# A change to a kernel

A Trainium2 kernel in raw Bass. Each change is traced through the code before it is run; then its result is given, and at the end why.

## The inputs

From the reference program:

~~~python
D_MODEL = 1024
BATCH = 1
SEQ = 256
DEPTH = 1
GRID_W = 64
ATT_HEADS = 8
ATT_KV_HEADS = 2
ATT_HEAD_DIM = 64
ATT_WIDTH = ATT_HEADS * ATT_HEAD_DIM
ATT_KV_WIDTH = ATT_KV_HEADS * ATT_HEAD_DIM
Q_BLOCK = 128
ROPE_THETA = 10000.0
HG_HEADS = 4
HG_DK = 128
HG_DV = 128
HG_WIDTH_K = HG_HEADS * HG_DK
HG_WIDTH_V = HG_HEADS * HG_DV
HG_CHUNK = 64
N_BRANCH = 2
IN_SPLITS = (ATT_WIDTH, ATT_KV_WIDTH, ATT_KV_WIDTH,
             HG_WIDTH_K, HG_WIDTH_K, HG_WIDTH_K, HG_WIDTH_V, HG_WIDTH_V,
             N_BRANCH * D_MODEL)
IN_WIDTH = sum(IN_SPLITS)
PEER_HEADS = 8
PEER_NKEYS = 128
PEER_N_EXPERTS = PEER_NKEYS * PEER_NKEYS
PEER_DKEY = 256
PEER_TOPK = 16
PEER_TOKEN_BLOCK = 128
PLE_DIM = 256
EPS = 1e-6
ATTN_WIDTH = D_MODEL // 2
ATTN_HEAD_DIM = 64
N_ATTN_HEADS = ATTN_WIDTH // ATTN_HEAD_DIM
MLSTM_WIDTH = D_MODEL - ATTN_WIDTH
N_MLSTM_HEADS = 4
MLSTM_HEAD_DIM = MLSTM_WIDTH // N_MLSTM_HEADS
MLSTM_CHUNK = 64
CONV_WIDTH = 4
ATTN_BLOCK = 128
N_MOD = 6
def setup_inputs(seed=0):
    out = dict(first_inputs(seed))
    for name, value in second_inputs(seed + 1).items():
        if name != "x":
            out[name + "_2"] = value
    return out
def setup_inputs(seed=0):
    import zlib
    import numpy as np
    out = dict(_drawn_inputs(seed))
    spreads = {}
    factors = {'norm_mix': 2.936,
     'q_norm': 8.0,
     'k_norm': 8.0,
     'hg_lb_raw': 5.286,
     'hg_out_norm': 3.672,
     'norm_ple': 66.32,
     'g_mix_2': 4.669,
     'b_conv_2': 31.896,
     'b_igate_2': 64.0,
     'q_norm_g_2': 8.0,
     'k_norm_g_2': 8.0,
     'mlstm_norm_g_2': 30.745,
     'g_ffn_2': 12.958,
     'norm_ffn': 3.111}
    for name, (base, spread) in spreads.items():
        noise = np.random.default_rng([zlib.crc32(name.encode()), seed]).standard_normal(out[name].shape)
        drawn = base * np.exp(spread * noise) if base else spread * noise
        out[name] = __import__('jax').numpy.asarray(drawn.astype(out[name].dtype))
    for name, factor in factors.items():
        out[name] = (out[name] * factor).astype(out[name].dtype)
    return out
~~~

## The kernel

This version passes the check below. Parts that the changes do not touch are left out, as marked.

~~~python
from contextlib import ExitStack
import numpy as np
import concourse.bass as bass
from concourse import mybir
F32 = mybir.dt.float32
U32 = mybir.dt.uint32
U8 = mybir.dt.uint8
ALU = mybir.AluOpType
ACT = mybir.ActivationFunctionType
AX = mybir.AxisListType.X
P = 128
S = 256
NB = S // P
D = 1024
KD = D // P
EPS = 1e-6
HD = 64
AH, AKV = 8, 2
# ... lines 19 to 35 left out
W_SLOTS = 3
# ... lines 37 to 43 left out
FF_ORDER = [("P1", "P2", "P5", "P6", "P3", "P7", "P4")] + [("P1", "P5", "P6", "P3", "P7", "P2", "P4")] * 10
DOWN_BANK = {"P1": 7, "P2": 2, "P3": 3, "P5": 4, "P6": 5, "P7": 6, "P4": 0}
DOWN_ORDER = ("P1", "P2", "P3", "P5", "P6", "P7", "P4")
DOWN_LAST = ("P1", "P6", "P5", "P7", "P2", "P3", "P4")
def pairs_of(i):
    return min(4, FC - 4 * i) // 2
def ff_steps(j, product):
    return 7 * j + FF_ORDER[j].index(product) + 1
# ... lines 52 to 64 left out
L_LB = 0
# ... lines 66 to 73 left out
def route_list():
    after = {}
    starts = {(0, 1): 2, (0, 2): 9, (0, 3): 15, (1, 0): 21, (1, 1): 27, (1, 2): 34, (1, 3): 43}
    for (b, q), m in starts.items():
        for piece, step in enumerate((0, 1, 2, 3, 4) if q == 1 and b == 0 else (0, 1, 3, 4, 5)):
            after.setdefault(m + step, []).append((b, q, piece))
    return after
ROUTE_AFTER = route_list()
BEST_AFTER = {m: p[:2] for m, pieces in ROUTE_AFTER.items() for p in pieces if p[2] == 3}
QUERY_FROM = {3: (0, 2), 7: (0, 3), 11: (1, 0), 15: (1, 2), 19: (1, 3)}
LATE_SCORE = 24
SEARCH = [(b, q) for b in range(NB) for q in range(PAIRS)]
SC_SLOT = {(0, 0): 0, (0, 1): 1, (0, 2): 0, (0, 3): 1, (1, 0): 2, (1, 1): 3, (1, 2): 0, (1, 3): 1}
SC_BEFORE = {(0, 2): (0, 0), (0, 3): (0, 1), (1, 2): (0, 2), (1, 3): (0, 3)}
def slot_list():
    first = [1, 4, 5, 3, 2, 6, 7, 0]
    place = first * 3 + [8, 9]
    while len(place) < NB * SLOTS:
        place.append(place[len(place) - RING])
    return place
PLACE = slot_list()
LANDED = [16 * PLACE[:k + 1].count(PLACE[k]) for k in range(NB * SLOTS)]
def tile_list():
    ada = [(f"ada{i}", 4, D, "w_ada", 512 * ADA_PARTS[i], 0) for i in range(12)]
    at, t_in = 0, {}
    for n, w in (("q", 512), ("kv", 256), ("hq", 512), ("hf", 512), ("hb", 512), ("hi", 512), ("hg", 512),
                 ("g0", 512), ("g1", 512), ("g2", 512), ("g3", 512)):
        t_in[n] = ("in_" + n, KD, w, "w_in", 0, at)
        at += w
    t = [t_in[n] for n in ("hf", "hb", "q", "kv", "hq", "hi", "hg")]
    t += [t_in["g0"], t_in["g1"], ada[0], t_in["g2"], ada[1], t_in["g3"]]
    t += [("up_att", 4, D, "w_up_att", 0, 0), ada[2], ada[3]]
    t += [("out1", KD, 512, "w_out", 0, 512)]
    t += [(f"peer_q{i}", KD, 512, "peer_wq", 0, 512 * i) for i in (0, 2, 3)]
    t += [("ple_proj", 2, D, "ple_proj", 0, 0)]
    t += [(f"ple{i}", KD, 512, "ple_gate", 0, 512 * i) for i in range(2)]
    in2 = {n: ("in2_" + n, KD, 512, "w_in_2", 0, 512 * i) for i, n in enumerate(("q", "k", "v", "qm", "km", "vm", "og"))}
    t += [in2["q"], in2["k"], in2["v"], in2["qm"], ada[8], in2["km"], ada[9], in2["vm"], ada[6], in2["og"], ada[7]]
    t += [(f"out2_{i}", KD, 512, "w_out_2", 0, 512 * i) for i in range(2)]
    for i in FF_TILES:
        w = min(512, FF - 512 * i)
        t += [(f"gate{i}", KD, w, "w_gate", 0, 512 * i)]
        if i != 1:
            t += [(f"up{i}", KD, w, "w_up", 0, 512 * i)]
    t += [(f"down{i}", min(4, FC - 4 * i), D, "w_down", 512 * i, 0) for i in range(6)]
    return t
TILES = tile_list()
TILE_NO = {t[0]: n for n, t in enumerate(TILES)}
def product_list():
    def turned(n):
        return [(n, b, h) for b in range(NB) for h in range(2)]
    def half(n, b):
        return [(n, b, h) for h in range(2)]
    def rows(n):
        return [(n, b) for b in range(NB)]
    def cols(n, halves=2):
        return [(n, h) for h in range(halves)]
    def level(n):
        lv = LEVELS - 1 - n
        return [("g_A", lv, i) for i in range(2)]
    p = half("n1T", 0) + half("n1T", 1) + cols("in_hf") + cols("in_hb") + rows("in_q") + rows("in_kv") + cols("in_hq")
    p += [("in_hi", 0), ("a_qT", 0), ("a_qT", 1), ("a_kT",), ("in_hi", 1)]
    p += [("a_S", 0, i, g) for i in range(2) for g in range(2)] + [("in_hg", 0)]
    p += [("a_S", 1, i, g) for i in range(2) for g in range(2)]
    p += [("a_PT", 0, sb, q) for sb in range(NB) for q in range(2)] + [("in_hg", 1), ("a_Y", 0)]
    p += [("a_PT", 1, sb, q) for sb in range(NB) for q in range(2)]
    p += [("g_diag", 0), ("g_diag", 1), ("a_Y", 1)] + level(0)
    for n in range(1, LEVELS):
        i, h = (n - 1) // 2, (n - 1) % 2
        p += [(f"in_g{i}", h)] + level(n)
    p += [("in_g3", 1), ("g_O", 0), ("g_O", 1), ("up_att", 0), ("up_att", 1), ("up_att", 2), ("g_OT", 0), ("g_OT", 1)]
    p += [("up_att", 3), ("up_hg", 0, 0), ("up_hg", 0, 1)]
    p += [("out0", 0), ("out1", 0), ("up_hg", 1, 0)]
    p += half("n2T", 0) + [("peer_q0", 0, 0), ("keys", 0, 0, 0), ("up_hg", 1, 1), ("peer_q0", 0, 1), ("keys", 0, 0, 1)]
    p += [("out0", 1), ("out1", 1), ("peer_q1", 0)] + half("n2T", 1) + [("keys", 0, 1), ("peer_q1", 1)]
    for b, q in QUERY_FROM.values():
        p += [(f"peer_q{q}", b), ("keys", b, q)]
    p += [("keys", 1, 1)]
    p += half("experts", 0)
    p += half("n3T", 0) + [("ple_proj", b, h) for b in range(NB) for h in range(2)] + [("ple0", 0), ("ple1", 0)]
    p += half("n4T", 0) + half("experts", 1)
    p += half("n3T", 1) + [("ple0", 1), ("ple1", 1), ("in2_q", 0), ("in2_k", 0)] + half("n4T", 1)
    p += [("mix_y", 0), ("in2_q", 1), ("in2_k", 1), ("mix_z", 0, 0), ("mix_x", 0, 0)]
# ... lines 157 to 166 left out
PLAN = {name: n for n, name in enumerate(product_list())}
MIX_TILES = ("in2_v",)
MIX_COLS = (False,)
MIX_ORDER = [(0, p) for p in ("P1", "P2", "P6", "P5", "P7", "P3", "P4")]
MIX_STEPS = [n for n in MIX_ORDER if n[1] in ("P1", "P5", "P6", "P7")]
MIX_COPIES = [n for n in MIX_ORDER if n[1] not in ("P2", "P3")]
MIX_ADDS = [(0, "P2"), (0, "P7"), (0, "P3")]
MIX_BANKS = {("mix_y", 0): 6, ("in2_q", 1): 7, ("in2_k", 1): 2, ("mix_z", 0, 0): 0, ("mix_x", 0, 0): 1}
# ... lines 175 to 210 left out
def two_blocks(nc, a, out):
    with ExitStack() as ctx:
# ... lines 213 to 230 left out
        wring = sb("wring", W_SLOTS * TILE)
        ps = ctx.enter_context(nc.psum_tensor("ps", [P, 8, 512], F32))
# ... lines 233 to 290 left out
        cut = at(rows2, D, 512)
# ... lines 292 to 347 left out
        tile_landed = [sem(f"tile_landed{i}") for i in range(W_SLOTS)]
# ... lines 349 to 362 left out
        ms_ready, rstd_ready, h_ready = sem("ms_ready"), sem("rstd_ready"), sem("h_ready")
# ... lines 364 to 382 left out
        mix_summed, mix_in_ready = sem("mix_summed"), sem("mix_in_ready")
# ... lines 384 to 396 left out
        def ff_tile(j):
# ... lines 398 to 401 left out
            slot = TILE_NO[f"{n}{i}"] % W_SLOTS * TILE
# ... lines 403 to 422 left out
        def down_tile(i):
            k = 2 * pairs_of(i)
            slot = TILE_NO[f"down{i}"] % W_SLOTS * TILE
# ... lines 426 to 438 left out
        def wait_ff_tile(eng, j):
# ... lines 440 to 442 left out
            else:
                no = TILE_NO[f"{n}{i}"]
                eng.wait_ge(tile_landed[no % W_SLOTS], 16 * (no // W_SLOTS + 1))
        def mix_tile(t):
            slot = TILE_NO[MIX_TILES[t]] % W_SLOTS * TILE
            return wring[:, slot:slot + TILE].rearrange("p (c n) -> p c n", c=KD)
        def mix_quarter(t, f, k):
            return mix_tile(t)[:, 4 * k:4 * k + 4, f * 256:(f + 1) * 256]
        def mix_sums(n):
            return mix_sum[n].rearrange("p (c w) -> p c w", c=4)
# ... lines 453 to 464 left out
            if t == 3:
                return vm[:, b, 2 * f:2 * f + 2, 0:P]
            return conv_in[t].rearrange("p (c t) -> p c t", c=4)[:, 2 * f:2 * f + 2, b * P:(b + 1) * P]
        def wait_copied(eng, t, product):
            eng.wait_ge(mix_copied, MIX_COPIES.index((t, product)) + 1)
        def wait_added(eng, t, product):
            eng.wait_ge(mix_added, MIX_ADDS.index((t, product)) + 1)
        def wait_step(eng, t, product):
            eng.wait_ge(mix_step, MIX_STEPS.index((t, product)) + 1)
        def wait_chain(eng, t, kind):
            if kind == "y":
                wait_product(eng, "mix_y", t)
            else:
                wait_product(eng, f"mix_{kind}", t, int(MIX_COLS[t]))
        STATS = [(n, b) for n in ("norm0", "a", "g", "norm1") for b in range(NB)]
        STATS += [("norm2", 0), ("norm3", 0), ("norm2", 1), ("norm3", 1)]
        STATS += [(n, b) for n in ("da", "m", "norm4") for b in range(NB)]
        STAT = [{"a": 10, "g": 4, "da": 16, "m": 4}.get(n, 1) for n, _ in STATS]
        STAT_AT = [sum(STAT[:i]) for i in range(len(STAT))]
        A_STAT, G_STAT, DA_STAT, M_STAT = (STATS.index((n, 0)) for n in ("a", "g", "da", "m"))
        GROUPED = [n for n, w in enumerate(STAT) if w > 1]
        def norm_stat(k, b):
            return STATS.index((f"norm{k}", b))
        def stat(t, n):
            return t[:, STAT_AT[n]:STAT_AT[n] + STAT[n]]
        block = ctx.enter_context(nc.Block())
        @block.sync
        def _(sp):
            sp.dma_start(x[:, 0, :], a["x"][0:P, :]).then_inc(x_landed[0], 16)
            sp.dma_start(lane[:, :], a["lane"]).then_inc(lane_landed, 16)
            sp.dma_start(ident, a["const"][:, C_IDENT:C_IDENT + P]).then_inc(ident_landed, 16)
            for n, (name, k, w, src, r0, c0) in enumerate(TILES):
                if name == "out1":
                    wait_product(sp, "g_A", 0, 1)
                    sp.dma_start(subkeys, a["subkeys"]).then_inc(keys_landed, 16)
                    wait_product(sp, "g_O", 1)
                    sp.dma_start(out0_home, a["w_out"].rearrange("(c p) n -> p c n", p=P)[:, :, 0:512])\
                      .then_inc(out0_landed, 16)
                if n >= W_SLOTS:
                    before = TILES[n - W_SLOTS][0]
                    if before.startswith("ada"):
                        sp.wait_ge(ada_made, ADA_ORDER.index(int(before[3:])) + 1)
                    elif before.startswith("down"):
                        sp.wait_ge(down_used, int(before[4:]) + 1)
                    elif before in MIX_TILES:
                        wait_chain(sp, MIX_TILES.index(before), "x")
                    elif before != "up0" and before[:-1] in ("gate", "up"):
                        sp.wait_ge(step_done, 7 * (FF_PRODUCTS.index((before[:-1], int(before[-1]))) + 1))
                    else:
                        sp.wait_ge(product_done, 1 + max(v for p, v in PLAN.items() if p[0] == before))
                if name == "in_g2":
                    wait_product(sp, "a_Y", 1)
                    sp.dma_start(up_hg, a["w_up_hg"].rearrange("(c p) n -> p c n", p=P)).then_inc(up_hg_landed, 16)
                if name == "in2_q":
                    sp.wait_ge(pair_landed[ring_at(LAST_ROW - 2)], LANDED[LAST_ROW - 2])
                slot = n % W_SLOTS * TILE
                if n == 0:
                    t = wring[:, 0:TILE].rearrange("p (c n) -> p c n", c=k)
                    rows_ = a[src][0:D, :].rearrange("(c p) n -> p c n", p=P)[:, :, c0:c0 + w]
                    sp.dma_start(t[:, 0:4], rows_[:, 0:4]).then_inc(first_half, 16)
                    sp.dma_start(t[:, 4:8], rows_[:, 4:8]).then_inc(tile_landed[0], 16)
                    sp.dma_start(x[:, 1, :], a["x"][P:S, :]).then_inc(x_landed[1], 16)
                    continue
                sp.dma_start(wring[:, slot:slot + k * w].rearrange("p (c n) -> p c n", c=k),
                             a[src][r0:r0 + k * P, :].rearrange("(c p) n -> p c n", p=P)[:, :, c0:c0 + w])\
                  .then_inc(tile_landed[n % W_SLOTS], 16)
                if name == "peer_q0":
                    wait_product(sp, "up_att", 3)
                    sp.dma_start(q1_home, a["peer_wq"].rearrange("(c p) n -> p c n", p=P)[:, :, 512:1024])\
                      .then_inc(q1_landed, 16)
                if n == 1:
                    sp.dma_start(gains[:, :], a["gains"]).then_inc(rows_landed, 16)
                    sp.dma_start(const[:, 0:C_IDENT], a["const"][:, 0:C_IDENT]).then_inc(const_landed, 16)
                    sp.dma_start(const[:, C_SEL:C_END], a["const"][:, C_SEL:C_END]).then_inc(const_landed, 16)
                    sp.dma_start(lmask[:, :], a["lmask"]).then_inc(mask_landed, 16)
                    sp.dma_start(c_row[:, :], a["c"].partition_broadcast(P)).then_inc(c_landed, 16)
                if name == "in2_q":
                    wait_product(sp, "experts", NB - 1, 1)
                if name in ("in2_q", "in2_v"):
                    i = 4 if name == "in2_q" else 5
                    if i == 5:
                        sp.wait_ge(ada_made, ADA_ORDER.index(4) + 1)
                    p0 = 512 * ADA_PARTS[i]
                    sp.dma_start(ada_home.rearrange("p (c n) -> p c n", c=4),
                                 a["w_ada"][p0:p0 + 512, :].rearrange("(c p) n -> p c n", p=P)).then_inc(home_landed, 16)
                if name == "gate1":
                    sp.dma_start(up1_home, a["w_up"].rearrange("(c p) n -> p c n", p=P)[:, :, 512:1024])\
                      .then_inc(up1_landed, 16)
                    wait_product(sp, "n5T", 1, 1)
                if name in ("gate1", "gate5"):
                    i = 10 if name == "gate1" else 11
                    if i == 11:
                        sp.wait_ge(ada_made, ADA_ORDER.index(10) + 1)
                    p0 = 512 * ADA_PARTS[i]
                    sp.dma_start(ada_home2.rearrange("p (c n) -> p c n", c=4),
                                 a["w_ada"][p0:p0 + 512, :].rearrange("(c p) n -> p c n", p=P)).then_inc(home_landed, 16)
                if name == "in2_q":
                    sp.dma_start(if_home, a["w_if"].rearrange("(c p) n -> p c n", p=P)).then_inc(if_landed, 16)
            for n, (b, h) in enumerate(((1, 1), (0, 0), (0, 1), (1, 0))):
                sp.wait_ge(x_ready, n + 1)
                c = slice(h * 512, (h + 1) * 512)
                sp.dma_start(out[b * P:(b + 1) * P, c], x[:, b, c]).then_inc(stored, 16)
            sp.wait_ge(stored, 2 * NB * 16)
        @block.tensor
        def _(pe):
            made = [0]
            def reserved(*name):
                pe.wait_ge(bank_emptied[BANK[name]], TURN[name])
                return ps[:, BANK[name], :]
            def begin(*name):
                n = PLAN[name]
                assert n == made[0], (name, n, made[0])
                made[0] += 1
                if TURN[name]:
                    pe.wait_ge(bank_emptied[BANK[name]], TURN[name])
                return ps[:, BANK[name], :]
            def tile(name, k, w):
                n = TILE_NO[name]
                pe.wait_ge(tile_landed[n % W_SLOTS], 16 * (n // W_SLOTS + 1))
                slot = n % W_SLOTS * TILE
                return wring[:, slot:slot + k * w].rearrange("p (c n) -> p c n", c=k)
            def turn(name, src, blocks=range(NB)):
                for b in blocks:
                    for h in range(2):
                        o = begin(name, b, h)
                        for c in range(4):
                            last = nc.tensor.transpose(o[:, c * P:(c + 1) * P],
                                                       src[:, b, (4 * h + c) * P:(4 * h + c + 1) * P], ident)
                        last.then_inc(product_done, 1)
            def by_rows(name, lhs, k=KD, w=512, wide=512, blocks=range(NB)):
                wt = tile(name, k, wide)
                for b in blocks:
                    for c0 in range(0, wide, w):
                        o = begin(*((name, b) if wide == w else (name, b, c0 // w)))
                        for c in range(k):
                            last = nc.tensor.matmul(o[:, 0:w], lhs[:, c, b * P:(b + 1) * P], wt[:, c, c0:c0 + w],
                                                    start=(c == 0), stop=(c == k - 1))
                        last.then_inc(product_done, 1)
            def by_cols(name, w=512, src=hT, halves=None):
                wt = tile(name, KD, w)
                for h in range(w // 256) if halves is None else halves:
                    o = begin(name, h)
                    for c2 in range(2):
                        for c in range(KD):
                            n0 = (2 * h + c2) * P
                            last = nc.tensor.matmul(o[:, c2 * S:(c2 + 1) * S], wt[:, c, n0:n0 + P], src[:, c, :],
# ... lines 611 to 661 left out
            pe.wait_ge(h_ready, 1)
            turn("n1T", h_t, [0])
            wait_turned("n1T", [0])
            def by_block(name, b, src):
                wt = tile(name, KD, 512)
                for h in range(2):
                    o = ps[:, BANK[(name, h)], :]
                    for c2 in range(2):
                        n0 = (2 * h + c2) * P
                        for c in range(KD):
                            last = nc.tensor.matmul(o[:, c2 * S + b * P:c2 * S + (b + 1) * P], wt[:, c, n0:n0 + P],
                                                    src[:, c, b * P:(b + 1) * P], start=(c == 0), stop=(c == KD - 1))
# ... lines 674 to 678 left out
            for pieces, halves in (((0, 2), (0, 1)), ((1,), (0, 1)), ((3,), (0, 1))):
                if pieces == (3,):
                    pe.wait_ge(h_ready, 2)
                    turn("n1T", h_t, [1])
                for c0 in halves:
                    if c0:
                        tile("in_hf", KD, 512)
                    for n in pieces:
                        o = ps[:, BANK[("in_hf", n // 2)], n % 2 * S:n % 2 * S + P]
                        for c in range(4 * c0, 4 * c0 + 4):
# ... lines 689 to 794 left out
            def turn_query(b):
                pe.wait_ge(h_ready, 3 + b)
# ... lines 797 to 820 left out
            for h in range(2):
                if h == 0:
                    pe.wait_ge(h_half, 1)
                else:
                    pe.wait_ge(h_ready, 3)
# ... lines 826 to 933 left out
            def ple_gate(i, c0):
                name = f"ple{i}"
                wt = tile(name, KD, 512)
                o = begin(name, 0) if c0 == 0 else ps[:, BANK[(name, 0)], :]
                for c in range(c0, c0 + 2):
                    last = nc.tensor.matmul(o, h3T[:, c, 0:P], wt[:, c, :], start=(c == 0), stop=(c == KD - 1))
                if c0 == KD - 2:
                    last.then_inc(product_done, 1)
            for m in range(HALF_BATCHES, BATCHES):
                experts(m, banks)
                if m == PLE_TURN:
                    pe.wait_ge(h_ready, 5)
# ... lines 946 to 951 left out
                if 0 <= m - PLE_GATE < 8:
                    ple_gate((m - PLE_GATE) // 4, (m - PLE_GATE) % 4 * 2)
# ... lines 954 to 956 left out
                if m == PLE_LAST:
                    pe.wait_ge(h_ready, 6)
# ... lines 959 to 964 left out
            wt = tile("in2_q", KD, 512)
            q_sums = reserved("in2_q", 0)
# ... lines 967 to 971 left out
            pe.wait_ge(h_ready, 7)
# ... lines 973 to 977 left out
            begin("in2_q", 0)
            first_mixer(range(6, 8)).then_inc(product_done, 1)
            by_rows("in2_k", hT2, blocks=[0])
            pe.wait_ge(h_ready, 8)
            turn("n4T", h_t, [1])
            def mix(t, product):
                fed = [[hT2[:, 4 * k:4 * k + 4, b * P:(b + 1) * P] for b in range(NB)] for k in range(2)]
                chain = {"P2": "y", "P3": "z", "P5": "z"}.get(product, "x")
                start = product in ("P1", "P2", "P5")
                if product == "P1":
                    tile(MIX_TILES[t], KD, 512)
                    w, h = mix_quarter(t, 0, 0), fed[0][0]
                elif product == "P2":
                    w, h = mix_quarter(t, 0, 1), fed[1][0]
                elif product == "P5":
                    pe.wait_ge(mix_summed, 4 * t + 1)
                    pe.wait_ge(mix_in_ready, 1)
                    w, h = mix_sums(0), mix_in[:, 0]
                elif product == "P6":
                    pe.wait_ge(mix_summed, 4 * t + 2)
                    pe.wait_ge(mix_in_ready, 2)
                    wait_copied(pe, t, "P1")
                    w, h = mix_sums(1), mix_in[:, 1]
                elif product == "P3":
                    pe.wait_ge(mix_summed, 4 * t + 3)
                    wait_copied(pe, t, "P5")
                    w, h = mix_sums(2), fed[1][1]
                elif product == "P7":
                    pe.wait_ge(mix_summed, 4 * t + 4)
                    pe.wait_ge(mix_in_ready, 3)
                    wait_copied(pe, t, "P6")
                    w, h = mix_quarter(t, 1, 0), mix_in[:, 2]
                else:
                    pe.wait_ge(mix_in_ready, 4)
                    wait_copied(pe, t, "P7")
                    w, h = mix_quarter(t, 1, 1), mix_in[:, 3]
# ... lines 1014 to 1035 left out
            by_rows("in2_q", hT2, blocks=[1])
            by_rows("in2_k", hT2, blocks=[1])
            for t, product in MIX_ORDER[2:]:
                mix(t, product)
            for n in ("in2_qm", "in2_km"):
                by_cols(n, src=hT2)
# ... lines 1042 to 1078 left out
            for n, row in enumerate((5, 7)):
# ... lines 1080 to 1155 left out
            def turn_fed(b):
                pe.wait_ge(h_ready, 9 + b)
# ... lines 1158 to 1168 left out
            def step(j, product):
# ... lines 1170 to 1187 left out
                elif product == "P5":
# ... lines 1189 to 1196 left out
                elif product == "P6":
# ... lines 1198 to 1242 left out
            for product in ("P5", "P6", "P3", "P7"):
# ... lines 1244 to 1250 left out
            def down(product, tiles):
                o = ps[:, DOWN_BANK[product], :]
                for i in tiles:
                    w, wide, fed = pairs_of(i), down_sums(i), fed_sums(i)
                    if product == "P1":
                        tile(f"down{i}", 2 * w, D)
                        pe.wait_ge(ff_ready, FF_TILES.index(i) + 1)
# ... lines 1258 to 1263 left out
                    elif product == "P5":
# ... lines 1265 to 1267 left out
                    elif product == "P6":
# ... lines 1269 to 1283 left out
            for i in range(4):
                for product in DOWN_ORDER:
                    if i == 0:
# ... lines 1287 to 1290 left out
                        elif product == "P5":
# ... lines 1292 to 1301 left out
        def _(act):
# ... lines 1303 to 1311 left out
            def rsqrt(n):
                act.wait_ge(ms_ready, GROUPED.index(n) + 1)
                link(nc.scalar.activation(stat(lnms, n), stat(ms, n), ACT.Ln))
                nc.scalar.activation(stat(rstd, n), stat(lnms, n), ACT.Exp, scale=-0.5).then_inc(rstd_ready, 1)
            def rsqrt_both(n):
                for i in range(NB):
                    act.wait_ge(ms_ready, GROUPED.index(n + i) + 1)
# ... lines 1319 to 1329 left out
            def move(dst, *name, n=512, src=None):
                wait_product(act, *name)
                nc.scalar.activation(dst, bank(name, n) if src is None else src, ACT.Copy).then_inc(emptied(*name), 1)
            def move_turned(name, to):
                for b in range(NB):
                    for h in range(2):
                        o = BANK[(name, b, h)]
                        move(to[:, 4 * h:4 * h + 4, b * P:(b + 1) * P], name, b, h,
                             src=ps[:, o, :].rearrange("p (c t) -> p c t", c=4))
# ... lines 1339 to 1346 left out
            for d, n in enumerate(("in_hf", "in_hb")):
# ... lines 1348 to 1381 left out
            def probs_out(b):
                for q in range(2):
                    o = BANK[("a_PT", b, 0, q)]
                    move(a_PT[:, 0, 4 * q:4 * q + 4, :], "a_PT", b, 0, q,
                         src=ps[:, o, :].rearrange("p (c t) -> p c t", c=4))
            move(hi[:, 0, :], "in_hi", 0)
            for b in range(NB):
                o = BANK[("a_qT", b)]
                move(a_qT[:, :, b * P:(b + 1) * P], "a_qT", b, src=ps[:, o, :].rearrange("p (c t) -> p c t", c=4))
# ... lines 1391 to 1400 left out
            for b in range(NB):
                o = BANK[("a_Y", b)]
                move(yT[:, :, b * P:(b + 1) * P], "a_Y", b, src=ps[:, o, :].rearrange("p (c t) -> p c t", c=4))
# ... lines 1404 to 1411 left out
            for b in range(NB):
                o = BANK[("g_OT", b)]
                move(oT[:, :, b * P:(b + 1) * P], "g_OT", b, src=ps[:, o, :].rearrange("p (c t) -> p c t", c=4))
            def query_turned(b):
                for h in range(2):
                    o = BANK[("n2T", b, h)]
                    move(h2T[b][:, 4 * h:4 * h + 4, :], "n2T", b, h, src=ps[:, o, :].rearrange("p (c t) -> p c t", c=4))
            def query_out(b, q):
                n = (f"peer_q{q}", b)
                move(pqT, *n, src=ps[:, BANK[n], :].rearrange("p (c t) -> p c t", c=4))
            def scores_out(b, q):
                if (b, q) in SC_BEFORE:
                    act.wait_ge(searched, SEARCH.index(SC_BEFORE[(b, q)]) + 1)
                o = BANK[("keys", b, q)]
                move(sc[(b, q)], "keys", b, q, src=ps[:, o, :].rearrange("p (c t) -> p c t", c=4))
# ... lines 1427 to 1430 left out
            def spread(m):
# ... lines 1432 to 1441 left out
                if m in BEST_AFTER:
                    best(SEARCH.index(BEST_AFTER[m]) + 1)
# ... lines 1444 to 1446 left out
            for h in range(2):
                c = slice(2 * h, 2 * h + 2)
                move(pqT[:, c, :], "peer_q0", 0, h, src=bank(("peer_q0", 0, h), 2 * P).rearrange("p (c t) -> p c t", c=2))
                if h:
                    move(sc[(0, 0)][:, c, :], "keys", 0, 0, 1,
                         src=bank(("keys", 0, 0, 1), 2 * P).rearrange("p (c t) -> p c t", c=2))
# ... lines 1453 to 1483 left out
            def ple_tanh(b, i):
                wait_product(act, f"ple{i}", b)
                if b:
                    act.wait_ge(ple_done, i + 1)
                nc.scalar.activation(tmp2[:, i * 512:(i + 1) * 512], bank((f"ple{i}", b)), ACT.Tanh, scale=0.5)\
# ... lines 1489 to 1518 left out
            def mix_copy(t, product):
# ... lines 1520 to 1522 left out
                else:
# ... lines 1524 to 1526 left out
                    to = mix_part(t, ("P1", "P5", "P6", "P7").index(product))
                nc.scalar.activation(to, mix_bank(t, "z" if product == "P5" else "x"), ACT.Copy).then_inc(mix_copied, 1)
# ... lines 1529 to 1542 left out
            for name, dst in (("d_qT", d_qT), ("d_kT", d_kT)):
                for b in range(NB):
                    o = BANK[(name, b)]
                    move(dst[:, :, b * P:(b + 1) * P], name, b, src=ps[:, o, :].rearrange("p (c t) -> p c t", c=4))
            move(if_parts, "if_parts")
            def values_out(b):
                move(vm[:, b, :, 0:P], "in2_vm", b, src=bank(("in2_vm", b)).rearrange("p (h n) -> p h n", h=GH))
# ... lines 1550 to 1579 left out
            for q in range(2):
                move(d_PT0[:, 4 * q:4 * q + 4, :], "d_PT", 0, 0, q,
                     src=bank(("d_PT", 0, 0, q)).rearrange("p (c t) -> p c t", c=4))
            for s_b in range(NB):
                for q in range(2):
                    move(d_PT1[:, s_b, 4 * q:4 * q + 4, :], "d_PT", 1, s_b, q,
                         src=bank(("d_PT", 1, s_b, q)).rearrange("p (c t) -> p c t", c=4))
            rsqrt(M_STAT + 1)
            def mixed(name, lo, b):
                move(hT2[:, lo:lo + 4, b * P:(b + 1) * P], name, b,
                     src=bank((name, b)).rearrange("p (c t) -> p c t", c=4))
# ... lines 1591 to 1610 left out
            for j, (kind, i) in enumerate(FF_PRODUCTS):
# ... lines 1612 to 1614 left out
                part_out(j, "P5", 1, part_at(j, 1))
                if j >= 2 and kind == "up":
                    gate_tanh(j - 1)
                part_out(j, "P6", 0, part_at(j, 2))
                part_out(j, "P7", 0, part_at(j, 3))
                if kind == "gate" and i:
                    act.wait_ge(ff_ready, FF_TILES.index(i))
# ... lines 1622 to 1628 left out
        def _(pool):
# ... lines 1630 to 1648 left out
                link(nc.gpsimd.tensor_tensor(c, c, lane[:, L_ADA + (4 + j) * KD:L_ADA + (5 + j) * KD], ALU.add))
                pool.dma_start(gate_out[j].rearrange("(c p) -> p c", p=P), c,
                               allow_slow_non_contiguous=True).then_inc(gates_out, 16)
                pool.wait_ge(gates_out, 16 * (j + 1))
                pool.dma_start(mod[:, j, :], gate_out[j].partition_broadcast(P)).then_inc(mod_ready, 16)
            pool.wait_ge(ada_made, ADA_ORDER.index(3) + 1)
            modulation(0)
            wait_product(pool, "up_hg", 1, 1)
            pool.dma_start(pT, a["pT"].rearrange("(c p) t -> p c t", p=P)).then_inc(pT_landed, 16)
            for k in range(NB * SLOTS):
                if k in (TOPK // 2, TOPK):
                    pool.wait_ge(indexed, 2 * k // TOPK + 1)
                elif k % (SLOTS // PAIRS) == 0:
                    pool.wait_ge(indexed, k // (SLOTS // PAIRS) + (3 if k else 1))
                if 4 <= k < 8:
                    pool.wait_ge(pair_landed[ring_at(k - 4)], LANDED[k - 4])
                if k < 8 and ring_at(k) == 2:
                    pool.wait_ge(merged_ready, 4)
                if k < 8 and ring_at(k) in (6, 7):
                    wait_product(pool, "out0", 1)
                if k < 8 and ring_at(k) == 0:
                    wait_product(pool, "out1", 1)
                if 8 <= k < 24:
                    pool.wait_ge(pair_free, k - 8 + 1)
                elif k in (24, 25):
                    wait_product(pool, "peer_q1", 1)
                elif k >= 26:
                    pool.wait_ge(pair_free, k - RING + 1)
                pool.indirect_dma_start(pair_ring[:, ring_at(k), :], None, a["peer_uv"],
                                        bass.IndirectOffsetOnAxis(idx_t[:, k:k + 1], 0))\
                    .then_inc(pair_landed[ring_at(k)], 16)
            wait_product(pool, "experts", NB - 1, 1)
            def mix_made(t):
                q, n = [[mix_quarter(t, f, k) for k in range(2)] for f in range(2)], TILE_NO[MIX_TILES[t]]
                add = nc.gpsimd.tensor_tensor
                pool.wait_ge(tile_landed[n % W_SLOTS], 16 * (n // W_SLOTS + 1))
                if t:
                    wait_step(pool, t - 1, "P5")
                else:
                    pool.wait_ge(h_ready, 7)
                add(mix_sums(0), q[1][0], q[1][1], ALU.add).then_inc(mix_summed, 1)
                if t:
                    wait_step(pool, t - 1, "P6")
                pool.wait_ge(mix_summed, 4 * t + 1)
                add(mix_sums(1), mix_sums(0), q[0][0], ALU.subtract).then_inc(mix_summed, 1)
                if t:
                    wait_chain(pool, t - 1, "z")
                pool.wait_ge(mix_summed, 4 * t + 2)
                add(mix_sums(2), q[0][1], mix_sums(1), ALU.subtract).then_inc(mix_summed, 1)
                add(q[1][0], q[0][0], q[1][0], ALU.subtract).then_inc(mix_summed, 1)
            mix_made(0)
            pool.wait_ge(ada_made, ADA_ORDER.index(9) + 1)
            gate_row(0)
            pool.wait_ge(ada_made, ADA_ORDER.index(7) + 1)
            modulation(1)
            pool.wait_ge(ada_made, ADA_ORDER.index(11) + 1)
            gate_row(1)
        @block.vector
        def _(dve):
            steps = [0]
            def link(ins):
                steps[0] += 1
                ins.then_inc(dve_step, 1)
                dve.wait_ge(dve_step, steps[0])
            tt = nc.vector.tensor_tensor
            ts = nc.vector.tensor_scalar
            stt = nc.vector.scalar_tensor_tensor
            def mean(n, width):
                ts(stat(ms, n), stat(ms, n), 1.0 / width, EPS, ALU.mult, ALU.add).then_inc(ms_ready, 1)
            def group_squares(n, src, sq, groups, width):
                link(tt(sq, src, src, ALU.mult))
                link(nc.vector.tensor_reduce(stat(ms, n), sq.rearrange("p (g n) -> p g n", g=groups), AX, ALU.add))
                mean(n, width)
            def scale(k, b, gain_row=None):
                dve.wait_ge(rstd_ready, norm_stat(k, b) + 1)
                r = stat(rstd, norm_stat(k, b))
                if gain_row is None:
                    ts(h_t[:, b, :], x[:, b, :], r, None, ALU.mult).then_inc(h_ready, 1)
                else:
                    stt(h_t[:, b, :], x[:, b, :], r, gain_row, ALU.mult, ALU.mult).then_inc(h_ready, 1)
            def turned(name, b, to, gain_cols, shift_cols=None):
                for h in range(2):
                    wait_product(dve, name, b, h)
# ... lines 1732 to 1746 left out
            r0, r1 = lane[:, L_LB:L_LB + 8], lane[:, L_LB + 8:L_LB + 16]
            link(tt(lbs[:, 16:24], r0, r1, ALU.max))
            tt(lbs[:, 0:8], r0, lbs[:, 16:24], ALU.subtract)
            tt(lbs[:, 8:16], r1, lbs[:, 16:24], ALU.subtract).then_inc(lb_sub, 1)
# ... lines 1751 to 1761 left out
            def ada_sums(i, chunks):
                if i in HOME_COUNT:
                    landed, count, t = home_landed, HOME_COUNT[i], ada_home if i < 8 else ada_home2
                else:
                    n = TILE_NO[f"ada{i}"]
                    landed, count = tile_landed[n % W_SLOTS], n // W_SLOTS + 1
                    t = at(wring, n % W_SLOTS * TILE, TILE)
# ... lines 1769 to 1816 left out
            for b in range(NB):
# ... lines 1818 to 1834 left out
                tt(o5[:, :, :, 0, :], o5[:, :, :, 0, :], r5[:, :, :, 0, :], ALU.subtract)
# ... lines 1836 to 1867 left out
            def differences(n):
# ... lines 1869 to 1872 left out
                tt(e4[:, :, 0, :], ref, p4[:, :, 0, :], ALU.subtract)
                tt(e4[:, :, 1, :], p4[:, :, 1, :], ref, ALU.subtract).then_inc(g_diff, 1)
# ... lines 1875 to 1978 left out
            for h in range(2):
                c = slice(h * 512, (h + 1) * 512)
                stt(h_t[:, 0, c], x[:, 0, c], stat(rstd, norm_stat(1, 0)), gain[:, c], ALU.mult, ALU.mult)\
                    .then_inc(h_ready if h else h_half, 1)
            def top16(values, indices, src, spare):
                link(nc.vector.max(values[:, 0:8], src))
                link(nc.vector.match_replace(spare, values[:, 0:8], src, NEG))
                nc.vector.max_index(indices[:, 0:8], values[:, 0:8], src)
# ... lines 1987 to 2010 left out
            def located(b, q, h0, h1):
# ... lines 2012 to 2017 left out
                tt(best_v[:, h0:h1, :], best_v[:, h0:h1, :], g_max[:, h0:h1].unsqueeze(2).to_broadcast([P, n, TOPK]),
                   ALU.subtract).then_inc(best_ready, 1)
# ... lines 2020 to 2032 left out
            def located_one(b, q, h):
# ... lines 2034 to 2037 left out
                tt(best_v[:, h, :], best_v[:, h, :], g_max[:, h:h + 1].to_broadcast([P, TOPK]), ALU.subtract)\
# ... lines 2039 to 2086 left out
            def route_eight_more():
# ... lines 2088 to 2104 left out
                tt(best_v[:, 0, :], best_v[:, 0, :], g_max[:, 0:1].to_broadcast([P, TOPK]), ALU.subtract)\
# ... lines 2106 to 2111 left out
            def route_piece(b, q, piece):
# ... lines 2113 to 2121 left out
                else:
                    weighed(b, q, 0, 2, SEARCH.index((b, q)) + 1)
# ... lines 2124 to 2158 left out
            def ple_add(b, i):
                n = (f"ple{i}", b)
# ... lines 2161 to 2168 left out
                    dve.sem_inc(x_whole, 1)
            def qk_out(n, b):
                i = ("in2_q", "in2_k").index(n)
                wait_product(dve, n, b)
                nc.vector.tensor_copy(qk2[:, b, i * 512:(i + 1) * 512], bank((n, b))).then_inc(emptied(n, b), 1)
            for m in range(HALF_BATCHES, BATCHES):
                dots(m)
                for piece in ROUTE_AFTER.get(m, ()):
                    route_piece(*piece)
                if m == PLE_TURN:
                    scale(2, 0)
                if m == PLE_TURN + 1:
                    turned("n3T", 0, h3T, lane[:, L_PLE:L_PLE + KD])
                if m == PLE_GATE + 5:
                    ple_add(0, 0)
                if m == PLE_GATE + 9:
                    ple_add(0, 1)
                if m == PLE_LAST - 1:
                    scale(3, 0)
                if m == PLE_LAST + 1:
                    dve.wait_ge(modc_ready, 1)
                    turned("n4T", 0, hT2, modc[:, KD:2 * KD], modc[:, 0:KD])
            scale(2, 1)
            turned("n3T", 1, h3T, lane[:, L_PLE:L_PLE + KD])
            ada_sums(4, range(4))
            qk_out("in2_q", 0)
            ple_add(1, 0)
            ple_add(1, 1)
            scale(3, 1)
            qk_out("in2_k", 0)
            turned("n4T", 1, hT2, modc[:, KD:2 * KD], modc[:, 0:KD])
            for h in range(2):
                wait_moved(dve, "n4T", 1, h)
            fed = [[hT2[:, 4 * k:4 * k + 4, b * P:(b + 1) * P] for b in range(NB)] for k in range(2)]
            tt(mix_in[:, 0], fed[0][1], fed[0][0], ALU.subtract).then_inc(mix_in_ready, 1)
            dve.wait_ge(mix_in_ready, 1)
            tt(mix_in[:, 1], fed[1][1], mix_in[:, 0], ALU.subtract).then_inc(mix_in_ready, 1)
            tt(mix_in[:, 2], fed[1][1], fed[0][1], ALU.subtract).then_inc(mix_in_ready, 1)
            dve.wait_ge(mix_in_ready, 2)
            tt(mix_in[:, 3], fed[1][0], mix_in[:, 1], ALU.subtract).then_inc(mix_in_ready, 1)
            def mix_add(t, product):
                if product == "P2":
                    wait_copied(dve, t, "P1")
                    wait_chain(dve, t, "y")
                    tt(mix_out(t, 0, 0), mix_part(t, 0), mix_bank(t, "y"), ALU.add).then_inc(mix_added, 1)
                    wait_added(dve, t, "P2")
                    dve.sem_inc(emptied("mix_y", t), 1)
                elif product == "P3":
                    wait_copied(dve, t, "P6")
                    wait_chain(dve, t, "z")
                    tt(mix_out(t, 0, 1), mix_part(t, 2), mix_bank(t, "z"), ALU.add).then_inc(mix_added, 1)
                    wait_added(dve, t, "P3")
                    for n in range(1 + int(MIX_COLS[t])):
                        dve.sem_inc(emptied("mix_z", t, n), 1)
                else:
                    wait_copied(dve, t, "P7")
                    tt(mix_out(t, 1, 1), mix_part(t, 3), mix_part(t, 1), ALU.add).then_inc(mix_added, 1)
            mix_add(0, "P2")
            ada_sums(5, range(4))
            for n in ("in2_q", "in2_k"):
                qk_out(n, 1)
            for b in range(NB):
                wait_moved(dve, "in2_q", b)
                wait_moved(dve, "in2_k", b)
# ... lines 2233 to 2246 left out
            for i, n in enumerate(("in2_qm", "in2_km")):
# ... lines 2248 to 2277 left out
            stt(row[2], row[3], 2.0, row[1], ALU.mult, ALU.subtract).then_inc(m_abs, 1)
            link(nc.vector.memset(row[9], 0.0))
            dve.wait_ge(m_log, 1)
            link(tt(row[3], row[3], row[2], ALU.subtract))
            link(nc.vector.tensor_tensor_scan(row[4], one[0:GH, :].to_broadcast([GH, S]), row[3], 0.0, ALU.mult, ALU.add))
            link(tt(row[5], row[0], row[4], ALU.subtract))
# ... lines 2284 to 2307 left out
            for i in range(2):
                wait_product(dve, "m_M", i)
                mb = heads(bank(("m_M", i)), 2)
                tt(DT0[:, 2 * i:2 * i + 2, :], tri.unsqueeze(1).to_broadcast([P, 2, S]), mb, ALU.subtract)
                tt(DT1[:, 2 * i:2 * i + 2, :], tri[:, 0:P].unsqueeze(1).to_broadcast([P, 2, P]), mb[:, :, P:S],
                   ALU.subtract).then_inc(m_D, 1)
# ... lines 2314 to 2355 left out
            def gated_add(src, gate_row, b, c, t, factor):
                link(stt(t, src, factor, gate_row[:, c], ALU.mult, ALU.mult))
# ... lines 2358 to 2369 left out
            def weight_sums(j, which):
# ... lines 2371 to 2375 left out
                for m in which:
                    if m == 0:
                        tt(sums[:, 0], q[1][0], q[1][1], ALU.add).then_inc(w_summed, 1)
                    elif m == 1:
                        dve.wait_ge(w_summed, 4 * j + 1)
                        tt(sums[:, 1], sums[:, 0], q[0][0], ALU.subtract).then_inc(w_summed, 1)
                    elif m == 2:
                        dve.wait_ge(w_summed, 4 * j + 2)
                        tt(sums[:, 2], q[0][1], sums[:, 1], ALU.subtract).then_inc(w_summed, 1)
                    else:
                        tt(q[1][0], q[0][0], q[1][0], ALU.subtract).then_inc(w_summed, 1)
# ... lines 2387 to 2400 left out
            tt(h_sum[:, 0], fed[0][1], fed[0][0], ALU.subtract).then_inc(h_summed, 1)
            dve.wait_ge(h_summed, 1)
            tt(h_sum[:, 1], fed[1][1], h_sum[:, 0], ALU.subtract).then_inc(h_summed, 1)
            tt(h_sum[:, 2], fed[1][1], fed[0][1], ALU.subtract).then_inc(h_summed, 1)
            dve.wait_ge(h_summed, 2)
            tt(h_sum[:, 3], fed[1][0], h_sum[:, 1], ALU.subtract).then_inc(h_summed, 1)
            def gated(j):
                i = FF_PRODUCTS[j][1]
                w = 512 * pairs_of(i)
                dve.wait_ge(ff_exp, FF_TILES.index(i) + 1)
                stt(ff_g[:, 0:w], ff_e[:, 0:w], 1.0, ff_g[:, 0:w], ALU.add, ALU.mult).then_inc(ff_gated, 1)
            def fed_out(j):
# ... lines 2413 to 2416 left out
                dve.wait_ge(ff_gated, FF_TILES.index(i) + 1)
                to = gT[:, 4 * i:4 * i + 2 * pairs_of(i), :].rearrange("p c t -> p (c t)")
                tt(to, to, ff_g[:, 0:w], ALU.mult).then_inc(ff_ready, 1)
            def fed_summed(i):
                if i >= 2:
                    dve.wait_ge(down_used, i - 1)
                dve.wait_ge(ff_ready, FF_TILES.index(i) + 1)
# ... lines 2424 to 2426 left out
                tt(sums[:, 1], sums[:, 0], q[0][0], ALU.subtract).then_inc(g_summed, 1)
                dve.wait_ge(g_summed, 4 * i + 2)
                tt(sums[:, 2], q[0][1], sums[:, 1], ALU.subtract).then_inc(g_summed, 1)
                tt(q[1][0], q[0][0], q[1][0], ALU.subtract).then_inc(g_summed, 1)
            def down_summed(i):
                n, at_sum = TILE_NO[f"down{i}"], 4 * (len(FF_PRODUCTS) + i)
                dve.wait_ge(tile_landed[n % W_SLOTS], 16 * (n // W_SLOTS + 1))
# ... lines 2434 to 2438 left out
                tt(sums[:, 0], q[0][1], q[0][0], ALU.subtract).then_inc(w_summed, 1)
                dve.wait_ge(w_summed, at_sum + 1)
                tt(sums[:, 1], q[1][1], sums[:, 0], ALU.subtract).then_inc(w_summed, 1)
                tt(q[0][1], q[1][1], q[0][1], ALU.subtract).then_inc(w_summed, 1)
                dve.wait_ge(w_summed, at_sum + 2)
                tt(sums[:, 2], q[1][0], sums[:, 1], ALU.subtract).then_inc(w_summed, 1)
            for j, (kind, i) in enumerate(FF_PRODUCTS):
# ... lines 2446 to 2464 left out
                if kind == "gate" and i:
                    dve.wait_ge(ff_ready, FF_TILES.index(i))
# ... lines 2467 to 2488 left out
            def last_sums(product):
                dve.wait_ge(last_done, DOWN_LAST.index(product) + 1)
                return ps[:, DOWN_BANK[product], :]
            def last_add(src, b, h, t):
                link(stt(t, src, 0.5, gate_row[:, half[h]], ALU.mult, ALU.mult))
# ... lines 2494 to 2496 left out
            link(tt(u2, p1, last_sums("P6"), ALU.add))
            link(tt(u4, u2, last_sums("P5"), ALU.add))
# ... lines 2499 to 2509 left out
def kernel(**inputs):
# ... lines 2511 to 2513 left out
    order = np.arange(AH * HD).reshape(AKV, AH // AKV, HD).transpose(1, 0, 2).reshape(-1)
    w_in = i["w_in"][0]
    arrays = {
        "x": i["x"][0], "w_in": np.concatenate([w_in[:, order], w_in[:, AH * HD:]], axis=1),
        "w_up_att": i["w_up_att"][0][order], "w_up_hg": i["w_up_hg"][0], "w_out": i["w_out"][0],
# ... lines 2519 to 2521 left out
        "w_ada": i["w_ada_2"][0].T, "c": i["c_2"][0], "ple_gate": i["ple_gate"][0],
# ... lines 2523 to 2577 left out
~~~

## The check

Each version is built for the chip and then run in the instruction-level simulator with its race detector on. The run must end, and the outputs must be finite and agree with the reference within bounds. A version can fail by a data race, a semaphore race, a deadlock, NaN or inf, wrong values, a read of memory that it has not written, or a refusal by the build. The simulator fills memory that was never written with NaN and refuses most reads of bytes that still belong to an earlier tile. The race detector takes semaphore waits and drains, with what follows from them, as order. Queue order serves between TensorE's matmuls and transposes, except in the row-tile case below; on another engine it does not order a compute instruction's write after an earlier compute instruction's read, whatever the distance. It also counts as data races, when nothing orders them, two engines on one PSUM bank and 32-partition quadrant, reads included; two matmuls from different row tiles of one tiling mode into one bank and quadrant; and two Pool instructions in which different Q7 cores both read or both write the same 16 partitions, the cores being counted from each operand's start partition. A wait on an engine's compute instruction covers its earlier compute instructions. Most reads of SBUF or PSUM bytes last written under another tensor's name are refused, padding included.

## Change 1, to the kernel above

~~~diff
--- before.py
+++ after.py
@@ -105,8 +105,8 @@
     t += [("up_att", 4, D, "w_up_att", 0, 0), ada[2], ada[3]]
     t += [("out1", KD, 512, "w_out", 0, 512)]
     t += [(f"peer_q{i}", KD, 512, "peer_wq", 0, 512 * i) for i in (0, 2, 3)]
+    t += [(f"ple{i}", KD, 512, "ple_gate", 0, 512 * i) for i in range(2)]
     t += [("ple_proj", 2, D, "ple_proj", 0, 0)]
-    t += [(f"ple{i}", KD, 512, "ple_gate", 0, 512 * i) for i in range(2)]
     in2 = {n: ("in2_" + n, KD, 512, "w_in_2", 0, 512 * i) for i, n in enumerate(("q", "k", "v", "qm", "km", "vm", "og"))}
     t += [in2["q"], in2["k"], in2["v"], in2["qm"], ada[8], in2["km"], ada[9], in2["vm"], ada[6], in2["og"], ada[7]]
     t += [(f"out2_{i}", KD, 512, "w_out_2", 0, 512 * i) for i in range(2)]
@@ -119,6 +119,11 @@
     return t
 TILES = tile_list()
 TILE_NO = {t[0]: n for n, t in enumerate(TILES)}
+def load_order():
+    order = [t[0] for t in TILES]
+    order.remove("in2_v")
+    order.insert(order.index("in2_q"), "in2_v")
+    return [TILE_NO[name] for name in order]
 def product_list():
     def turned(n):
         return [(n, b, h) for b in range(NB) for h in range(2)]
@@ -493,7 +498,8 @@
             sp.dma_start(x[:, 0, :], a["x"][0:P, :]).then_inc(x_landed[0], 16)
             sp.dma_start(lane[:, :], a["lane"]).then_inc(lane_landed, 16)
             sp.dma_start(ident, a["const"][:, C_IDENT:C_IDENT + P]).then_inc(ident_landed, 16)
-            for n, (name, k, w, src, r0, c0) in enumerate(TILES):
+            for n in load_order():
+                name, k, w, src, r0, c0 = TILES[n]
                 if name == "out1":
                     wait_product(sp, "g_A", 0, 1)
                     sp.dma_start(subkeys, a["subkeys"]).then_inc(keys_landed, 16)
@@ -515,7 +521,7 @@
                 if name == "in_g2":
                     wait_product(sp, "a_Y", 1)
                     sp.dma_start(up_hg, a["w_up_hg"].rearrange("(c p) n -> p c n", p=P)).then_inc(up_hg_landed, 16)
-                if name == "in2_q":
+                if name == "in2_v":
                     sp.wait_ge(pair_landed[ring_at(LAST_ROW - 2)], LANDED[LAST_ROW - 2])
                 slot = n % W_SLOTS * TILE
                 if n == 0:
@@ -538,10 +544,10 @@
                     sp.dma_start(const[:, C_SEL:C_END], a["const"][:, C_SEL:C_END]).then_inc(const_landed, 16)
                     sp.dma_start(lmask[:, :], a["lmask"]).then_inc(mask_landed, 16)
                     sp.dma_start(c_row[:, :], a["c"].partition_broadcast(P)).then_inc(c_landed, 16)
-                if name == "in2_q":
+                if name == "in2_v":
                     wait_product(sp, "experts", NB - 1, 1)
-                if name in ("in2_q", "in2_v"):
-                    i = 4 if name == "in2_q" else 5
+                if name in ("in2_v", "in2_k"):
+                    i = 4 if name == "in2_v" else 5
                     if i == 5:
                         sp.wait_ge(ada_made, ADA_ORDER.index(4) + 1)
                     p0 = 512 * ADA_PARTS[i]
@@ -558,7 +564,7 @@
                     p0 = 512 * ADA_PARTS[i]
                     sp.dma_start(ada_home2.rearrange("p (c n) -> p c n", c=4),
                                  a["w_ada"][p0:p0 + 512, :].rearrange("(c p) n -> p c n", p=P)).then_inc(home_landed, 16)
-                if name == "in2_q":
+                if name == "in2_v":
                     sp.dma_start(if_home, a["w_if"].rearrange("(c p) n -> p c n", p=P)).then_inc(if_landed, 16)
             for n, (b, h) in enumerate(((1, 1), (0, 0), (0, 1), (1, 0))):
                 sp.wait_ge(x_ready, n + 1)
~~~

### Trace

1. The diff, hunk by hunk.
 - `tile_list`: `ple0` and `ple1` now precede `ple_proj`, so indices 20 to 22 change tile, along with their slots in `wring` and their `tile_landed` semaphores.
 - `load_order()`: new. It moves only the load of `in2_v`, to just before `in2_q`; indices stay.
 - Load loop: walks `load_order()` and unpacks `TILES[n]`.
 - The `pair_landed` wait moves from `in2_q` to `in2_v`.
 - The `experts` wait and home load 4 move to `in2_v`; home load 5 moves from `in2_v` to `in2_k` (`ada_home`, `home_landed`).
 - The `if_home` load moves to `in2_v`.

2. Indices. hf, hb, q, kv, hq, hi, hg are 0 to 6; g0 7, g1 8, ada0 9, g2 10, ada1 11, g3 12, up_att 13, ada2 14, ada3 15, out1 16, peer_q0 17, peer_q2 18, peer_q3 19.
 Before: ple_proj 20, ple0 21, ple1 22. After: ple0 20 (slot 2), ple1 21 (slot 0), ple_proj 22 (slot 1). In both versions in2_q is 23 (slot 2), in2_k 24 (slot 0), in2_v 25 (slot 1), in2_qm 26 (slot 2).
 The new load order is 20, 21, 22, 25, 23, 24, 26 and on.

3. Do the landing counts survive the permutation? Slot 1 receives 22 then 25, slot 2 receives 20, 23, 26, and slot 0 receives 21 then 24. Each slot's order still ascends. `16 * (n // W_SLOTS + 1)` gives 128 for 22 and 144 for 25, and slot 1 has exactly those in sequence. Load 25 also waits for the products of 22, so two loads do not share a semaphore in flight. The counts are right.

4. First trips: n = 0, 1, 2 are unchanged, and `n == 0` still ends in `continue`. Middle trip n = 20 (`ple0`): `before` is `TILES[17]`, `peer_q0`, whose products are done early. n = 21 waits for `peer_q2`, and n = 22 for `peer_q3`, last product `("peer_q3", 1)`. `QUERY_FROM` starts that at batch 19, and `product_list` puts it before `n3T` block 0 and `ple_proj`. None of these needs a later tile, so they close.

5. Load 25 (`in2_v`): `before` is `TILES[22]`, `ple_proj`. The branch is the general one: `product_done` at 1 + PLAN of `("ple_proj", 1, 1)`. This is the same product that released `in2_q` before the change. The `pair_landed` wait stands at the same position as before. After its DMA comes `wait_product(sp, "experts", NB - 1, 1)`, then home load 4 and `if_home`. `("experts", 1, 1)` precedes `n3T` block 1 in the plan and is made without in2_q. This trip passes.

6. Load 23 (`in2_q`): `n - W_SLOTS` is 20, and `TILES[20]` is now `ple0`. The wait is `sp.wait_ge(product_done, 1 + max(v for p, v in PLAN.items() if p[0] == before))`. The ple0 products are `("ple0", 0)` and `("ple0", 1)`, and the maximum is the second. Before the change, index 20 was `ple_proj`, which finishes before the end of the expert batches. So the load of in2_q now waits for the gate product of block 1.

7. Question: does TensorE make `("ple0", 1)` before it asks for in2_q? After the batch loop the code reads `wt = tile("in2_q", KD, 512)`, then `q_sums = reserved("in2_q", 0)`, then five hidden lines, then `pe.wait_ge(h_ready, 7)`, then five hidden lines, then `begin("in2_q", 0)` and `first_mixer(range(6, 8))`. `tile` itself issues `pe.wait_ge(tile_landed[2], 16 * 8)`, that is 128, which only load 23 supplies as slot 2's eighth load (2, 5, 8, 11, 14, 17, 20, 23).

8. Where can `("ple0", 1)` stand? Its left operand is block 1 of `h3T`, from the transposes of `h_t` block 1. On VectorE the order is `scale(2, 1)`, then `turned("n3T", 1, h3T, ...)`. Counting `h_ready`: norm0 gives 1 and 2, norm1 3 and 4, `scale(2, 0)` 5, `scale(3, 0)` 6, `scale(2, 1)` 7, `scale(3, 1)` 8. So `n3T` block 1 needs `h_ready` 7, which TensorE awaits only after `tile("in2_q")`. `begin` asserts plan order: `n3T` 1, `ple0` 1, `ple1` 1, `in2_q` 0.
 This explains why `reserved` takes the in2_q bank without advancing the plan: the first chunks of in2_q fill time ahead of block 1's gates, and only `begin("in2_q", 0)` near the end counts it.

9. Could the hidden lines before `wt` hold the block 1 gates? They would have to read `h_t` block 1 before its printed wait of 7, and the passing version would then race. The printed waits place these products between `pe.wait_ge(h_ready, 7)` and `begin("in2_q", 0)`.

10. Could `product_done` reach the threshold otherwise? Each product adds one, and before `tile("in2_q")` TensorE has made at most everything through `("experts", 1, 1)`. The threshold lies at least three further on: two n3T transposes and `("ple0", 1)`. The partial in2_q chunks lie behind the same tile wait. Nothing else increments it in the printed code.

11. The cycle is therefore: SP waits at load 23 for `("ple0", 1)`; TensorE waits in `tile("in2_q")` for load 23; `("ple0", 1)` is later in TensorE's own stream. No timing avoids it.

12. The rest, briefly. Home load 5 behind in2_k waits for `ada_made` of part 4, which `ada_sums(4, ...)` supplies; it is never reached. Pool's `mix_made(0)` waits for slot 1 at 144 and has its data, but in-place writes there follow `h_ready` 7 and touch only slot 1. in2_qm at 26 waits for in2_q's products, also behind the cycle. No earlier race appeared in the moved loads: each keeps a release wait for its own slot.

13. Weighing: the slot counts, home loads and `in2_v` placement hold. The swap of ple_proj with ple0 changes which tile in2_q replaces, and the new release is a product that TensorE makes only after holding in2_q. The forecast is a hang of SP against TensorE near the end of the expert batches, certain on every schedule, with only the short hidden stretches leaving doubt.

Verdict before the run: it deadlocks (chance of passing: 4 in 100).

### Result

The version deadlocked.

~~~text
DeadlockException: Deadlock detected!
simulate(): machine quiescent with 17 timeline(s) still parked — deadlock:
  core 0 I-120: parked on SemWait { wait: SyncWait { sync_type: semaphore, id: 100, ant_name: Some("product_done"), wait_mode: sem_ge_imm, wait_value: Some(120), wait_reg: None }, receive_overhead_ns: 0 }
  core 0 I-2517: parked on SemWait { wait: SyncWait { sync_type: semaphore, id: 111, ant_name: Some("tile_landed2"), wait_mode: sem_ge_imm, wait_value: Some(128), wait_reg: None }, receive_overhead_ns: 12 }
  core 0 I-4920: parked on SemWait { wait: SyncWait { sync_type: semaphore, id: 100, ant_name: Some("product_done"), wait_mode: sem_ge_imm, wait_value: Some(120), wait_reg: None }, receive_overhead_ns: 4 }
  core 0 I-6261: parked on SemWait { wait: SyncWait { sync_type: semaphore, id: 196, ant_name: Some("ada_made"), wait_mode: sem_ge_imm, wait_value: Some(8), wait_reg: None }, receive_overhead_ns: 35 }
  core 0 I-8642: parked on SemWait { wait: SyncWait { sync_type: semaphore, id: 100, ant_name: Some("product_done"), wait_mode: sem_ge_imm, wait_value: Some(118), wait_reg: None }, receive_overhead_ns: 7 }
[cut]
~~~

## Why change 1 failed

Another version passed the same check. Against the failing version (the hunks that bear on the fault; 5 others are left out):

~~~diff
--- before.py
+++ after.py
@@ -105,8 +105,8 @@
     t += [("up_att", 4, D, "w_up_att", 0, 0), ada[2], ada[3]]
     t += [("out1", KD, 512, "w_out", 0, 512)]
     t += [(f"peer_q{i}", KD, 512, "peer_wq", 0, 512 * i) for i in (0, 2, 3)]
+    t += [("ple_proj", 2, D, "ple_proj", 0, 0)]
     t += [(f"ple{i}", KD, 512, "ple_gate", 0, 512 * i) for i in range(2)]
-    t += [("ple_proj", 2, D, "ple_proj", 0, 0)]
     in2 = {n: ("in2_" + n, KD, 512, "w_in_2", 0, 512 * i) for i, n in enumerate(("q", "k", "v", "qm", "km", "vm", "og"))}
     t += [in2["q"], in2["k"], in2["v"], in2["qm"], ada[8], in2["km"], ada[9], in2["vm"], ada[6], in2["og"], ada[7]]
     t += [(f"out2_{i}", KD, 512, "w_out_2", 0, 512 * i) for i in range(2)]
@@ -119,11 +119,6 @@
     return t
 TILES = tile_list()
 TILE_NO = {t[0]: n for n, t in enumerate(TILES)}
-def load_order():
-    order = [t[0] for t in TILES]
-    order.remove("in2_v")
-    order.insert(order.index("in2_q"), "in2_v")
-    return [TILE_NO[name] for name in order]
 def product_list():
     def turned(n):
         return [(n, b, h) for b in range(NB) for h in range(2)]
@@ -498,8 +493,7 @@
             sp.dma_start(x[:, 0, :], a["x"][0:P, :]).then_inc(x_landed[0], 16)
             sp.dma_start(lane[:, :], a["lane"]).then_inc(lane_landed, 16)
             sp.dma_start(ident, a["const"][:, C_IDENT:C_IDENT + P]).then_inc(ident_landed, 16)
-            for n in load_order():
-                name, k, w, src, r0, c0 = TILES[n]
+            for n, (name, k, w, src, r0, c0) in enumerate(TILES):
                 if name == "out1":
                     wait_product(sp, "g_A", 0, 1)
                     sp.dma_start(subkeys, a["subkeys"]).then_inc(keys_landed, 16)
~~~

The rule comes from the code: a load may not wait for a product that TensorE makes only after that same load. With `ple_proj` moved behind the gates, `TILES[20]` is `ple0`, so load 23 (`in2_q`) waits on `1 + max(v for p, v in PLAN.items() if p[0] == before)`, the product `("ple0", 1)`. TensorE first runs `wt = tile("in2_q", KD, 512)`, which needs `tile_landed2` at 16 * (23 // 3 + 1) = 128. Only after it come `pe.wait_ge(h_ready, 7)` and the block 1 gates.

The message fits: 128 on `tile_landed2` (I-2517), and 120 on `product_done` twice, likely SP's load (I-120) and ScalarE's `ple_tanh(1, 0)` (I-4920). The 118 is likely VectorE in `turned("n3T", 1, ...)`, since n3T block 1 gives 118 and 119, then `ple0` block 1 gives 120.

The repair puts `ple_proj` back at index 20, whose products lie before the expert batches end. It also drops `load_order()`. That is needed too: with the old tile order and `in2_v` still loaded first, load 25 would wait for `ple1` before in2_q is loaded (not run). Together these cure the cycle.

A chip would hang too: the waits can never be met, which the Trainium skill's page "Debugging Trainium Hangs" names as a usual cause of hangs.

The trace in hindsight. The deciding work is steps 6 to 8, with step 10: load 23 released by `("ple0", 1)`, TensorE holding at `tile("in2_q")`. The values 118 and 120 bear out "at least three further on": 118, 119, 120 above a count of 117.

Step 4 is loose where it says of `peer_q0` "whose products are done early": `("peer_q0", 1)` comes from key 11 of `QUERY_FROM`, though still before the gates, so nothing turns on it.

Step 9 rested on left-out lines; the parked TensorE wait settles that the gates lie beyond it. Step 12's view of Pool holds: the wait for `ada_made` at 8, likely Pool's after `mix_made(0)`, shows that the early `in2_v` load landed.

To carry over. When tiles in a slot ring are reordered or loaded early, recompute for each affected load which tile it replaces, and check that the last product of that tile stands, in TensorE's own stream, before TensorE's first wait for any tile that is loaded at or after that point.
